# A change to a kernel

A Trainium2 kernel in raw Bass. Each change is traced through the code before it is run; then its result is given, and at the end why.

## The inputs

From the reference program:

~~~python
D_MODEL = 1024
BATCH = 1
SEQ = 1024
DEPTH = 1
DEC_BATCH = 1
DEC_SEQ = 64
PAST_LEN = 512
CHUNK = 64
D_MIX = D_MODEL
POOL_WINDOWS = (2, 4, 8, 16)
POOL_GROUPS = len(POOL_WINDOWS)
POOL_WIDTH = D_MIX // 2
POOL_GROUP_DIM = POOL_WIDTH // POOL_GROUPS
POOL_HIST = max(POOL_WINDOWS) - 1
SB_WIDTH = D_MIX - POOL_WIDTH
SB_HEAD_DIM = 64
SB_HEADS = SB_WIDTH // SB_HEAD_DIM
QBLOCK = 128
N_GROUPS = 4
EXPERTS_PER_GROUP = 4
N_EXPERTS = N_GROUPS * EXPERTS_PER_GROUP
TOP_K = 2
D_EXPERT = D_MODEL // 4
ALPHA = (2 * DEPTH) ** 0.25
BETA = (8 * DEPTH) ** -0.25
LN_EPS = 1e-5
kernel_name = "hybrid_pool_stickbreak_hmoe_stream_step"
_drawn_inputs = setup_inputs
def setup_inputs(seed: int = 0) -> dict:
    key = jax.random.key(seed)
    ks = jax.random.split(key, 24)
    def nrm(k, shape, scale=1.0):
        return jax.random.normal(k, shape, jnp.float32) * scale
    d = D_MODEL
    col_scale = jnp.concatenate([
        jnp.full((POOL_WIDTH,), BETA, jnp.float32),
        jnp.ones((2 * SB_WIDTH,), jnp.float32),
        jnp.full((SB_WIDTH,), BETA, jnp.float32)])
    return {
        'x_prompt': nrm(ks[0], (BATCH, SEQ, d)),
        'x_sample': nrm(ks[1], (DEC_BATCH, DEC_SEQ, d)),
        'c_prompt': nrm(ks[2], (BATCH, d)),
        'c_sample': nrm(ks[3], (DEC_BATCH, d)),
        'cache_k': nrm(ks[4], (DEPTH, DEC_BATCH, PAST_LEN, SB_HEADS, SB_HEAD_DIM)),
        'cache_v': nrm(ks[5], (DEPTH, DEC_BATCH, PAST_LEN, SB_HEADS, SB_HEAD_DIM), BETA),
        'state_pool': nrm(ks[6], (DEPTH, DEC_BATCH, POOL_HIST, POOL_WIDTH), BETA),
        'w_mod': nrm(ks[7], (DEPTH, d, 6 * d), 0.1 * d ** -0.5),
        'b_mod': nrm(ks[8], (DEPTH, 6 * d), 0.02),
        'w_in': nrm(ks[9], (DEPTH, d, POOL_WIDTH + 3 * SB_WIDTH), d ** -0.5) * col_scale,
        'w_pool': nrm(ks[10], (DEPTH, POOL_GROUPS, POOL_GROUP_DIM, POOL_GROUP_DIM), POOL_GROUP_DIM ** -0.5),
        'pool_scale': 1.0 + nrm(ks[11], (DEPTH, POOL_WIDTH), 0.1),
        'w_out': nrm(ks[12], (DEPTH, D_MIX, d), BETA * D_MIX ** -0.5),
        'ln1_g': 1.0 + nrm(ks[13], (DEPTH, d), 0.05),
        'ln1_b': nrm(ks[14], (DEPTH, d), 0.02),
        'ln2_g': 1.0 + nrm(ks[15], (DEPTH, d), 0.05),
        'ln2_b': nrm(ks[16], (DEPTH, d), 0.02),
        'w_group': nrm(ks[17], (DEPTH, d, N_GROUPS), d ** -0.5),
        'b_group': nrm(ks[18], (DEPTH, N_GROUPS), 0.01),
        'w_router': nrm(ks[19], (DEPTH, d, N_EXPERTS), d ** -0.5),
        'b_router': nrm(ks[20], (DEPTH, N_EXPERTS), 0.01),
        'w_up': nrm(ks[21], (DEPTH, N_EXPERTS, d, 2 * D_EXPERT), d ** -0.5),
        'w_down': nrm(ks[22], (DEPTH, N_EXPERTS, D_EXPERT, d), BETA * D_EXPERT ** -0.5),
    }
def setup_inputs(seed=0):
    import zlib
    import numpy as np
    out = dict(_drawn_inputs(seed))
    spreads = {}
    factors = {'cache_k': 5.884,
     'cache_v': 2.904,
     'state_pool': 3.453,
     'ln2_b': 2.859,
     'b_group': 6.268,
     'b_router': 26.479}
    for name, (base, spread) in spreads.items():
        noise = np.random.default_rng([zlib.crc32(name.encode()), seed]).standard_normal(out[name].shape)
        drawn = base * np.exp(spread * noise) if base else spread * noise
        out[name] = __import__('jax').numpy.asarray(drawn.astype(out[name].dtype))
    for name, factor in factors.items():
        out[name] = (out[name] * factor).astype(out[name].dtype)
    return out
~~~

## The kernel

This version passes the check below. Parts that the changes do not touch are left out, as marked.

~~~python
from contextlib import ExitStack, contextmanager
import concourse.bass as bass
from concourse import mybir
ALU = mybir.AluOpType
ACT = mybir.ActivationFunctionType
AX_X = mybir.AxisListType.X
F32 = mybir.dt.float32
F32R = mybir.dt.float32r
BF16 = mybir.dt.bfloat16
I32 = mybir.dt.int32
P = 128
D = 1024
KC = D // P
SEQ, DEC = 1024, 64
NT = SEQ + DEC
PT = SEQ // P
TILES = PT + 1
# ... lines 18 to 27 left out
HIST = 15
EPS = 1e-5
ALPHA = 2.0 ** 0.25
FC = 16
CH = [(0, 364), (364, 364), (728, 362)]
HALF = 728
GROUPS = [(0, 2), (2, 4), (4, 6), (6, 9)]
NG, EPG, NE = 4, 4, 16
DE = 256
SLOT_TILES = (2 * NT - NE) // P + NE
SLOT_TILES_MIN = -(-2 * NT // P)
# ... lines 39 to 45 stand in the diff
def one_room(nc, ctx, shape, *tensors):
# ... lines 47 to 55 left out
def rooms(nc, ctx, *tensors):
    out = []
    for n, (name, shape, dt) in enumerate(tensors):
        guard = nc.sbuf_tensor(name, shape, dt)
        if n < len(tensors) - 1:
            out.append(guard.__enter__())
            guard.__exit__(None, None, None)
        else:
            out.append(ctx.enter_context(guard))
    return out
class Tally:
    def __init__(self, sem):
        self.sem, self.n, self.turns = sem, 0, 0
# ... lines 69 to 77 left out
    before = {t: t.n for t in per}
# ... lines 79 to 86 left out
def build(nc, x_prompt, x_sample, c_prompt, c_sample, cache_k, cache_v, state_pool,
# ... lines 88 to 90 left out
    def dram(name, shape, dt=F32):
        return nc.dram_tensor(name, shape, dt, kind="Internal").ap()
# ... lines 93 to 99 stand in the diff
        ident = osb("ident", [P, P])
# ... lines 101 to 106 stand in the diff
                 osb("tri", [P, P], BF16), osb("ones", [P, P], BF16), osb("tokrow", [P, 1]), osb("tokcol", [P, TILES], BF16),
                 osb("spare_row", [P, 1])]
        with ExitStack() as mid:
            proj = mid.enter_context(nc.sbuf_tensor("proj", [P, FC, NT], F32))
            utail = mid.enter_context(nc.sbuf_tensor("utail", [P, 4, 2, HIST], F32))
# ... lines 112 to 116 left out
            vprev = mid.enter_context(nc.sbuf_tensor("vprev", [P, 4], F32))
# ... lines 118 to 127 stand in the diff
            w_pool, pool_scale, w_group, w_router, b_group, b_router, cache_v):
    with ExitStack() as ctx:
        def sb(name, shape, dt=F32):
            return ctx.enter_context(nc.sbuf_tensor(name, shape, dt))
        def sem(name):
            return ctx.enter_context(nc.semaphore(name))
# ... lines 134 to 142 left out
        bias = sb("bias", [P, 2, 2])
# ... lines 144 to 176 left out
        IDENT, MODB, CONSTS = 2, 4, 7
# ... lines 178 to 265 left out
            def then(ins):
                step.inc(ins)
                pool.wait_ge(pool_step, step.n)
# ... lines 269 to 456 left out
            def then(ins):
                step.inc(ins)
                dve.wait_ge(a_dve, step.now)
# ... lines 460 to 582 left out
ORDER = (PT,) + tuple(range(PT))
# ... lines 584 to 613 left out
POOL_BESIDE = {
    0: "w1:0 w2:0 w1:1 w2:1 w1:2 w2:2 w1:3 w2:3 w1:4 w2:4 w1:5 w2:5 w1:6 w2:6 w1:7 w2:7 w1:8 w2:8",
# ... lines 616 to 622 stand in the diff
    nu = len(units)
    with ExitStack() as ctx:
        def sb(name, shape, dt=F32):
            return ctx.enter_context(nc.sbuf_tensor(name, shape, dt))
        def sem(name):
            return ctx.enter_context(nc.semaphore(name))
# ... lines 629 to 639 left out
        zeros = sb("zeros", [P, P])
        vlast = sb("vlast", [P, 4, TILES])
# ... lines 642 to 648 stand in the diff
        hi_flat = hi_room[:, :, :].rearrange("p a b -> p (a b)")
# ... lines 650 to 672 left out
        tail_turned, tail_copied, dv_ready, old_ready, dv_turned, dv_copied = map(
            sem, ("tail_turned", "tail_copied", "dv_ready", "old_ready", "dv_turned", "dv_copied"))
# ... lines 675 to 681 stand in the diff
        mix_done, mix_copied, xb_loaded, b_dve = map(sem, ("mix_done", "mix_copied", "xb_loaded", "b_dve"))
        summed, squared, var_ready, rstd_ready = [
            [sem(f"{what}_{of}") for of in ("x1", "hn2")] for what in ("summed", "squared", "var_ready", "b_rstd_ready")]
        res_ready, x1_ready, hn2_ready, x1_stored, hn2_stored = map(
            sem, ("res_ready", "x1_ready", "hn2_ready", "x1_stored", "hn2_stored"))
        h_turned, h_copied, logits_done, logits_copied = map(sem, ("h_turned", "h_copied", "logits_done", "logits_copied"))
        POOL_PIECES = ((0, 512), (512, 512), (SEQ, DEC))
# ... lines 689 to 695 stand in the diff
        tail_bank = {step: n % 8 for n, step in enumerate(tail_steps)}
        def bank(step, n):
# ... lines 698 to 755 left out
        def _(pool):
            pool.memset(mask[:, :], 0.0).then_inc(b_const, 1)
            pool.wait_ge(b_const, 1)
            pool.affine_select(out=mask[:, 512 - P:512], in_=mask[:, 512 - P:512], compare_op=ALU.is_gt, fill=1.0, base=0,
                               pattern=[[-1, P]], channel_multiplier=1).then_inc(b_const, 1)
# ... lines 761 to 770 stand in the diff
            count_up(prio[:, :], [[-1, EPG]], EPG, 0)
            count_up(tiota[:, :], [[1, TC]], 0, 0)
# ... lines 773 to 777 left out
            pool.memset(ones[:, :], 1.0).then_inc(b_const, 1)
            pool.wait_ge(b_const, CONSTS + 1)
            pool.affine_select(out=tri[:, :], in_=ones[:, :], compare_op=ALU.is_gt, fill=0.0, base=0,
                               pattern=[[1, P]], channel_multiplier=-1)
            def power(of, n):
                r = rows(ORDER[n])
                pool.wait_ge(var_ready[of], n + 1)
# ... lines 785 to 791 stand in the diff
                for g in range(4):
                    mm = pe.transpose(psum[0:HIST, 4 + b, g * P:(g + 1) * P], utail[:, g, b, :], ident[:, :])
# ... lines 794 to 1041 left out
        def _(dve):
            step_ = Tally(b_dve)
            gained = {}
            def then(ins):
                step_.inc(ins)
                dve.wait_ge(b_dve, step_.n)
# ... lines 1048 to 1110 left out
            def centre(of, n):
                r = rows(ORDER[n])
                dve.tensor_scalar(mean[of][0:r, n:n + 1], sums[of][0:r, n:n + 1], -1.0 / D, None, ALU.mult)
                dve.tensor_scalar(mean32[of][0:r, n:n + 1], sums[of][0:r, n:n + 1], -1.0 / (32 * D), None, ALU.mult).then_inc(summed[of], 1)
# ... lines 1115 to 1159 left out
            for u in range(nu + LAG + 1):
# ... lines 1161 to 1170 left out
                for step, n in beside(DVE_BESIDE, u):
# ... lines 1172 to 1188 left out
                    elif step in ("B1", "B2"):
# ... lines 1190 to 1196 stand in the diff
            return ctx.enter_context(nc.sbuf_tensor(name, shape, dt))
        def sem(name):
            return ctx.enter_context(nc.semaphore(name))
        NW = 3
# ... lines 1201 to 1203 left out
        UP, DN = KC * 2 * DE, 2 * D
        WE = UP + DN
# ... lines 1206 to 1212 stand in the diff
        sg = sb("sg", [P, DE])
# ... lines 1214 to 1216 left out
        minus = sb("minus", [P, P], F32R)
# ... lines 1218 to 1231 left out
        gates = sb("gates", [P, TILES, 2])
# ... lines 1233 to 1239 stand in the diff
        sv = sb("sv", [P, TILES, NE])
        slotf = sb("slotf", [P, TILES, 2])
        slots = sb("slots", [P, TILES, 2], I32)
        posi = sb("posi", [P, TILES, 2], I32)
        sti = sb("sti", [P, TILES, 2], I32)
# ... lines 1245 to 1258 stand in the diff
        tab = sb("tab", [P, TC], I32)
# ... lines 1260 to 1266 left out
        ids = sb("ids", [P, TC], I32)
        idst = sb("idst", [P, 2], I32)
        idsy = sb("idsy", [P, 2], I32)
        spare = sb("spare", [P, P])
        sums = sb("sums", [P, TILES])
        mean = sb("mean", [P, TILES])
# ... lines 1273 to 1277 left out
        assert (NE - 2) % NW == 2 and (NE - 1) % NW == 0
# ... lines 1279 to 1293 stand in the diff
        down_loaded = [sem(f"down_loaded{s}") for s in range(NW)]
        first_hi, up_ready, down_ready = map(sem, ("first_hi", "up_ready", "down_ready"))
        gathered = [sem("gathered0"), sem("gathered1")]
        idst_ready = sem("idst_ready")
        minus_ready, x_turned, xh_copied, x_lowed, x_ready = map(sem, ("minus_ready", "x_turned", "xh_copied", "x_lowed", "x_ready"))
# ... lines 1299 to 1310 stand in the diff
        def wide(ap, n):
# ... lines 1312 to 1314 left out
        def _(sp):
            def tiles_to(e):
                return sp.value_load(cumi[0:1, e:e + 1], min_val=1, max_val=SLOT_TILES + 1)
            def load(e):
# ... lines 1319 to 1334 left out
                sp.dma_start(we_raw[:, at + UP:at + WE].rearrange("p (k n) -> p k n", k=2), dn).then_inc(down_loaded[s], 16)
# ... lines 1336 to 1341 left out
                load(e)
# ... lines 1343 to 1371 stand in the diff
                    sp.wait_ge(finished, j + 1)
                else:
                    sp.wait_ge(normed, TILES)
                sp.dma_start(dst, x1[j][0:rows(j)]).then_inc(out_stored2, 16)
            sp.wait_ge(out_stored2, 16 * TILES)
        @block.vector
        def _(dve):
            step = Tally(r_dve)
            def then(ins):
                step.inc(ins)
                dve.wait_ge(r_dve, step.n)
# ... lines 1383 to 1452 left out
            def split(e, n):
# ... lines 1454 to 1463 left out
                dve.tensor_tensor(we_lo[:, a:b], raw, we_hi[:, a:b].bitcast(F32), ALU.subtract).then_inc(ready, 1)
# ... lines 1465 to 1469 left out
            for n in range(3):
# ... lines 1471 to 1483 stand in the diff
            split(0, 0)
# ... lines 1485 to 1523 stand in the diff
            dve.wait_ge(normed, TILES - 1)
            dve.scalar_tensor_tensor(out=last[0:r], in0=last[0:r], scalar=rs[0:r, TILES - 1:TILES], in1=l2b[0:r],
                                     op0=ALU.mult, op1=ALU.add).then_inc(normed, 1)
        @block.gpsimd
# ... lines 1528 to 1541 stand in the diff
                    pool.wait_ge(x_turned, turned)
                pool.indirect_dma_start(xg[:, t % 2, :], None, hn2_d, bass.IndirectOffsetOnAxis(ids[:, t:t + 1], 0)).then_inc(gathered[t % 2], 16)
            def fetch(s, named):
# ... lines 1545 to 1554 stand in the diff
                if turned is not None:
                    pool.wait_ge(act_turned, turned)
                pool.wait_ge(act_mid, t + 1)
                pool.tensor_tensor(actv[:, :], sg[:, :], au[:, DE:2 * DE], ALU.mult).then_inc(act_ready, 1)
# ... lines 1559 to 1565 left out
            less = pool.value_load(ntile[0:1, 0:1], min_val=SLOT_TILES_MIN // 2 - 1, max_val=SLOT_TILES // 2 - 2)
            with pool.Fori(1, less + 1) as i:
# ... lines 1568 to 1589 stand in the diff
                pool.tensor_scalar(var[0:r, j:j + 1], var[0:r, j:j + 1], 1.0 / D, EPS, ALU.mult, ALU.add).then_inc(d_vare, 1)
                pool.wait_ge(d_vare, j + 1)
                pool.tensor_tensor(rs[0:r, j:j + 1], var[0:r, j:j + 1], mhalf[0:r, 0:1], ALU.pow).then_inc(d_rstd, 1)
            def offset(j):
                r = rows(j)
                pool.wait_ge(normed, j + 1)
                pool.tensor_tensor(x1[j][0:r], x1[j][0:r], l2b[0:r], ALU.add).then_inc(finished, 1)
            power(0)
            for j in range(1, TILES):
                power(j)
# ... lines 1600 to 1606 stand in the diff
                if e == 1:
                    act.wait_ge(r_shift, 2)
                    act.activation(l2[:, :, :], l2[:, :, :], ACT.Exp).then_inc(r_exp, 1)
                for n, (lo, hi, loaded) in enumerate(((0, UP // 2, up_loaded[e][0]), (UP // 2, UP, up_loaded[e][1]), (UP, WE, down_loaded[e]))):
                    if e * 3 + n < BY_ACT:
                        a, b = e * WE + lo, e * WE + hi
                        act.wait_ge(loaded, 16)
                        act.activation(we_hi[:, a:b], we_raw[:, a:b], ACT.Copy).then_inc(first_hi, 1)
# ... lines 1615 to 1634 left out
            def low_act(t):
                act.wait_ge(at_lowed, t + 1)
                src = psum[:, 3, 0:2 * P].rearrange("p (k c) -> p k c", c=P)
                act.activation(at_lo[:, :, :], src, ACT.Copy).then_inc(at_ready, 1)
            def swish(t, free):
                act.wait_ge(up_done, t + 2)
                if free is not None:
# ... lines 1642 to 1654 stand in the diff
            high_first(1)
# ... lines 1656 to 1667 left out
            less = act.value_load(ntile[0:1, 0:1], min_val=SLOT_TILES_MIN // 2 - 1, max_val=SLOT_TILES // 2 - 2)
            with act.Fori(1, less + 1) as i:
                for s in range(2):
# ... lines 1671 to 1673 left out
                    low_x(t + 1, 1 - s)
# ... lines 1675 to 1699 stand in the diff
                act.wait_ge(gained, j + 1)
                act.wait_ge(d_rstd, j + 1)
                act.activation(x1[j][0:r], x1[j][0:r], ACT.Copy, scale=rs[0:r, j:j + 1]).then_inc(normed, 1)
# ... lines 1703 to 1707 left out
        def _(pe):
# ... lines 1709 to 1720 left out
            def by_slot(bank, lo, hi):
                for t in range(TILES):
                    r = rows(t)
                    for c in range(2):
                        mm = pe.matmul(psum[:, bank, 0:(hi - lo) * TC], onp[0:r, t, c, :],
                                       ont[0:r, t, c, lo:hi, :].rearrange("p n t -> p (n t)"),
                                       start=(t == 0 and c == 0), stop=(t == PT and c == 1))
                mm.then_inc(r_counts, 1)
# ... lines 1729 to 1769 left out
            def places(t):
                both = pe.value_load(tab[0:1, bass.ds(t, 1)], min_val=0, max_val=4095)
                return [(v & 15, nc.s_assert_within(pe.snap(((v >> 4) & 3) * WE), 0, (NW - 1) * WE,
                                                    skip_runtime_bounds_check_because=MADE_SO)) for v in (both & 63, both >> 6)]
            def up(t, s, place, copied, between):
# ... lines 1775 to 1779 left out
                for k in range(KC):
                    if isinstance(t, int) and t == 0 and k % (KC // 2) == 0:
                        pe.wait_ge(x_ready, 1 + k // (KC // 2))
                    if k % (KC // 2) == 0:
                        pe.wait_ge(up_ready, e * 2 + (1 + k // (KC // 2)))
                    for x, w in ((x_hi, we_hi), (x_hi, we_lo), (x_lo, we_hi)):
                        mm = pe.matmul(psum[:, 2, :], x[:, s, k, :], w[:, bass.ds(at + k * 2 * DE, 2 * DE)],
                                       start=(k == 0 and x is x_hi and w is we_hi), stop=(k == KC - 1 and x is x_lo))
# ... lines 1788 to 1794 stand in the diff
                if copied is not None:
                    pe.wait_ge(y_copied, copied)
                for k in range(2):
                    for x, w in ((at_hi, we_hi), (at_hi, we_lo), (at_lo, we_hi)):
# ... lines 1799 to 1805 stand in the diff
# ... lines 1806 to 1817 left out
# ... lines 1818 to 1824 stand in the diff
            up(1, 1, second, 1, step1)
            down(0, first, None)
            less = pe.value_load(ntile[0:1, 0:1], min_val=SLOT_TILES_MIN // 2 - 1, max_val=SLOT_TILES // 2 - 2)
# ... lines 1828 to 1840 left out
            with pe.Fori(1, less + 1) as i:
                for s in range(2):
# ... lines 1843 to 1886 stand in the diff
_OUTS = [(1, SEQ, D), (1, DEC, D), (1, 1, SEQ, HEADS, DH), (1, 1, SEQ, HEADS, DH), (1, 1, HIST, 512),
# ... lines 1888 to 1898 left out
    for i, shape in enumerate(_OUTS):
# ... lines 1900 to 1903 left out
~~~

## The check

Each version is built for the chip and then run in the instruction-level simulator with its race detector on. The run must end, and the outputs must be finite and agree with the reference within bounds. A version can fail by a data race, a semaphore race, a deadlock, NaN or inf, wrong values, a read of memory that it has not written, or a refusal by the build. The simulator fills memory that was never written with NaN and refuses most reads of bytes that still belong to an earlier tile. The race detector takes semaphore waits and drains, with what follows from them, as order. Queue order serves between TensorE's matmuls and transposes, except in the row-tile case below; on another engine it does not order a compute instruction's write after an earlier compute instruction's read, whatever the distance. It also counts as data races, when nothing orders them, two engines on one PSUM bank and 32-partition quadrant, reads included; two matmuls from different row tiles of one tiling mode into one bank and quadrant; and two Pool instructions in which different Q7 cores both read or both write the same 16 partitions, the cores being counted from each operand's start partition. A wait on an engine's compute instruction covers its earlier compute instructions. Most reads of SBUF or PSUM bytes last written under another tensor's name are refused, padding included.

## Change 1, to the kernel above

~~~diff
--- before.py
+++ after.py
@@ -39,7 +39,7 @@
 NSLOT = SLOT_TILES * P
 NLOG = NG + NE
 TC = SLOT_TILES + 4
-FF_ROWS = NT + P
+LATE = 2
 MASKED = -1.0e30
 def rows(i):
     return P if i < PT else DEC
@@ -93,7 +93,7 @@
     mod_d = dram("mod_d", [2, NMOD])
     x1_d = dram("x1_d", [NT, D])
     hn2_d = dram("hn2_d", [NT + P, D])
-    ff_d = dram("ff_d", [2 * FF_ROWS, D])
+    ff_d = dram("ff_d", [NT + P, D])
     with ExitStack() as outer:
         def osb(name, shape, dt=F32):
             return outer.enter_context(nc.sbuf_tensor(name, shape, dt))
@@ -101,6 +101,7 @@
         psum = outer.enter_context(nc.psum_tensor("psum", [P, 8, 512], F32))
         logits = osb("logits", [P, TILES, NLOG])
         mhalf = osb("mhalf", [P, 16])
+        mean_x1 = mhalf[:, 1:1 + TILES]
         with nc.sbuf_tensor("exs", [P, 2, HIST + DEC], F32) as exs:
             pass
         fixed = [osb("prio", [P, EPG]), osb("tiota", [P, TC], BF16), osb("tstart", [P, TC]), osb("ciota", [P, P], BF16),
@@ -118,10 +119,10 @@
             block_a(nc, ident, mhalf, psum, proj, utail, exs, mod_d, x_prompt, x_sample, c_prompt,
                     c_sample, w_mod, b_mod, w_in, state_pool, old_room, cache_k, wp, psc, wgr, blog, vprev,
                     w_pool, pool_scale, w_group, w_router, b_group, b_router, cache_v)
-            block_b(nc, ident, mhalf, psum, proj, utail, logits, fixed, mod_d, x1_d, hn2_d, x_prompt,
+            block_b(nc, ident, mhalf, psum, proj, utail, logits, fixed, mean_x1, mod_d, x1_d, hn2_d, ff_d, x_prompt,
                     x_sample, cache_v, old_room, wp, psc, wgr, blog, vprev, w_out, ln1_g, ln1_b,
                     k_prompt, v_prompt, pool_prompt, k_sample, v_sample, pool_sample)
-        block_c(nc, ident, mhalf, psum, logits, fixed, mod_d, x1_d, hn2_d, ff_d, w_up, w_down, ln2_g, ln2_b,
+        block_c(nc, ident, mhalf, psum, logits, fixed, mean_x1, mod_d, x1_d, hn2_d, ff_d, w_up, w_down, ln2_g, ln2_b,
                 y_prompt, y_sample)
 def block_a(nc, ident, mhalf, psum, proj, utail, exs, mod_d, x_prompt, x_sample, c_prompt, c_sample,
             w_mod, b_mod, w_in, state_pool, stage, cache_k, wp, psc, wgr, blog, vprev,
@@ -616,7 +617,7 @@
 }
 def beside(table, u):
     return [(step.split(":")[0], int(step.split(":")[1])) for step in table.get(u, "").split()]
-def block_b(nc, ident, mhalf, psum, proj, utail, logits, fixed, mod_d, x1_d, hn2_d, x_prompt, x_sample,
+def block_b(nc, ident, mhalf, psum, proj, utail, logits, fixed, mean_x1, mod_d, x1_d, hn2_d, ff_d, x_prompt, x_sample,
             cache_v, old_room, wp, psc, wgr, blog, vprev, w_out, ln1_g, ln1_b,
             k_prompt, v_prompt, pool_prompt, k_sample, v_sample, pool_sample):
     units = attention_units()
@@ -642,7 +643,7 @@
         edge = sb("edge", [P, 4, 2])
         sums = [sb("sums_x1", [P, TILES]), sb("sums_hn2", [P, TILES])]
         mean32 = [sb("mean32_x1", [P, TILES]), sb("mean32_hn2", [P, TILES])]
-        mean = [sb("mean_x1", [P, TILES]), sb("mean_hn2", [P, TILES])]
+        mean = [sb("mean_res", [P, TILES]), mean_x1]
         var = [sb("var_x1", [P, TILES]), sb("var_hn2", [P, TILES])]
         rs = [sb("rs_x1", [P, TILES]), sb("rs_hn2", [P, TILES])]
         vT = proj[:, 12:16, :]
@@ -675,7 +676,7 @@
         wo_loaded = [sem("wo_loaded0"), sem("wo_loaded1")]
         wo_hi_ready, wo_split, mix_hi_ready, mix_lo_ready = map(sem, ("wo_hi_ready", "wo_split", "mix_hi_ready", "mix_lo_ready"))
         rows_in, g1_in, sc2_in = map(sem, ("rows_in", "g1_in", "sc2_in"))
-        b_const, spare_zeroed = map(sem, ("b_const", "spare_zeroed"))
+        b_const, rows_zeroed = map(sem, ("b_const", "rows_zeroed"))
         pool_mixed, pool_copied = map(sem, ("pool_mixed", "pool_copied"))
         z_done, stay_ready, left_ready, a_turned, aT_copied, pv_done, att_copied = map(
             sem, ("z_done", "stay_ready", "left_ready", "a_turned", "aT_copied", "pv_done", "att_copied"))
@@ -689,7 +690,7 @@
         gather_made = 1
         sample_units = sum(u[0] == PT for u in units)
         EVEN = 112
-        CACHE_LOADS, EARLY_STORES, CONSTS = 16 * 4, 16 * (TILES + 2), 5
+        CACHE_LOADS, EARLY_STORES, CONSTS = 16 * 4, 16 * (TILES + 2), 6
         ACT_TILES, DVE_TILES = TILES // 2, TILES - TILES // 2
         block = ctx.enter_context(nc.Block())
         tail_steps = beside(PE_BESIDE, nu + LAG)
@@ -761,10 +762,11 @@
             pool.memset(v_sh[0:1, 0, :], 0.0).then_inc(b_const, 1)
             pool.memset(zeros[:, :], 0.0).then_inc(b_const, 1)
             pool.memset(logits[:, PT, :], 0.0).then_inc(b_const, 1)
+            pool.memset(mean_x1[:, :], 0.0).then_inc(b_const, 1)
             pool.wait_ge(rows_in, 16 * 5)
             pool.wait_ge(b_const, CONSTS)
             pool.dma_start(hn2_d[NT:NT + P, :].rearrange("p (k n) -> p k n", n=P),
-                           zeros[:, None, :].broadcast_to([P, KC, P])).then_inc(spare_zeroed, 16)
+                           zeros[:, None, :].broadcast_to([P, KC, P])).then_inc(rows_zeroed, 16)
             prio, tiota, tstart, ciota, tri, ones, tokrow, tokcol, spare_row = fixed
             def count_up(dst, pattern, base, down):
                 pool.iota(dst, pattern, base=base, channel_multiplier=down, allow_small_or_imprecise_dtypes=True)
@@ -785,7 +787,11 @@
                 pool.tensor_tensor(rs[of][0:r, n:n + 1], var[of][0:r, n:n + 1], mhalf[0:r, 0:1], ALU.pow).then_inc(rstd_ready[of], 1)
             for step, n in beside(POOL_BESIDE, 0):
                 power(0 if step == "w1" else 1, n)
-            pool.wait_ge(spare_zeroed, 16)
+                if n == 0 and step == "w2":
+                    for dst in (ff_d[0:SEQ, :].rearrange("(p a) (b n) -> p (a b) n", p=P, n=P),
+                                ff_d[SEQ:NT, :].rearrange("(p a) (b n) -> p (a b) n", p=DEC, n=P)):
+                        pool.dma_start(dst, zeros[0:dst.shape[0], None, :].broadcast_to(list(dst.shape))).then_inc(rows_zeroed, 16)
+            pool.wait_ge(rows_zeroed, 48)
         @block.tensor
         def _(pe):
             for b in range(2):
@@ -1190,7 +1196,7 @@
                         shift_up(int(step[1]) - 1, n)
                     else:
                         copy_logits(n)
-def block_c(nc, ident, mhalf, psum, logits, fixed, mod_d, x1_d, hn2_d, ff_d, w_up, w_down, ln2_g, ln2_b,
+def block_c(nc, ident, mhalf, psum, logits, fixed, mean_x1, mod_d, x1_d, hn2_d, ff_d, w_up, w_down, ln2_g, ln2_b,
             y_prompt, y_sample):
     with ExitStack() as ctx:
         def sb(name, shape, dt=F32):
@@ -1206,7 +1212,9 @@
         we_rows, we_hi = one_room(nc, ctx, [P, NW * WE], ("we_rows", F32), ("we_hi", F32R))
         we_raw, we_lo = one_room(nc, ctx, [P, NW * WE], ("we_raw", F32), ("we_lo", F32R))
         xg = sb("xg", [P, 2, D])
-        x_parts = sb("x_parts", [P, 4, KC, P], F32R)
+        late_y, x_parts = rooms(nc, ctx, ("late_y", [P, 4, D], F32), ("x_parts", [P, 4, KC, P], F32R))
+        late_hi = [x_parts[:, 2 + k].rearrange("p k c -> p (k c)") for k in range(LATE)]
+        late_lo = [x_parts[:, k].rearrange("p k c -> p (k c)") for k in range(LATE)]
         x_hi, x_lo = x_parts[:, 0:2], x_parts[:, 2:4]
         onp, yst = rooms(nc, ctx, ("onp", [P, TILES, 2, P], BF16), ("yst", [P, 2, D], F32))
         au = sb("au", [P, 2 * DE])
@@ -1233,7 +1241,16 @@
         gate_parts = [sb(f"gate_part{n}", [P, TILES, 2], BF16) for n in range(3)]
         both = sb("both", [P, TILES, NE], BF16)
         prio, tiota, tstart, ciota, tri, ones, tokrow, tokcol, spare_row = fixed
-        one_row = sb("one_row", [1, P])
+        late_ids = sb("late_ids", [P, LATE], I32)
+        late_gate = sb("late_gate", [P, LATE])
+        late_idf = sb("late_idf", [P, LATE])
+        late_own = sb("late_own", [P, LATE])
+        late_other = sb("late_other", [P, LATE])
+        late_at = sb("late_at", [P, LATE, TILES])
+        late_sum = sb("late_sum", [P, LATE])
+        late_mean = sb("late_mean", [P, LATE])
+        from_x1 = sb("from_x1", [P, TILES])
+        alpha = sb("alpha", [P, P])
         needi = sb("needi", [P, NE], I32)
         cum = sb("cum", [P, NE])
         base = sb("base", [P, NE])
@@ -1245,14 +1262,8 @@
         posb = sb("posb", [P, TILES, 2], BF16)
         stb = sb("stb", [P, TILES, 2], BF16)
         ahead = sb("ahead", [P, TILES, 2], BF16)
-        odd = sb("odd", [P, TILES, 2], I32)
-        upper = sb("upper", [P, TILES, 2])
-        upshift = sb("upshift", [P, TILES, 2], BF16)
-        shift_row = sb("shift_row", [P, TC])
-        idsf = sb("idsf", [P, TC])
-        out_ids = sb("out_ids", [P, TC], I32)
-        ont = sb("ont", [P, TILES, 2, 7, TC], BF16)
-        onf = ont[:, :, :, 6, :]
+        ont, late_places = rooms(nc, ctx, ("ont", [P, TILES, 2, 6, TC], BF16), ("late_places", [P, LATE, TILES, P], F32R))
+        onf = ont[:, :, :, 5, :]
         cmp = xg[:, 0, 0:TC * NE].rearrange("p (t e) -> p t e", e=NE)
         gslot = sb("gslot", [P, TC])
         texpf = sb("texpf", [P, TC])
@@ -1279,15 +1290,15 @@
         def tiles_in(buf, slot, n):
             return [buf[:, slot * WE + q * D:slot * WE + (q + 1) * D] for q in range(n)]
         x1 = tiles_in(we_raw, 1, 6) + tiles_in(we_rows, 1, 6)[3:]
-        l2g_row = tiles_in(we_rows, 1, 1)[0][0:1, :]
-        ff_low = tiles_in(we_raw, 2, 6) + tiles_in(we_rows, 2, 3)
-        l2b, g2s, g2p = tiles_in(we_rows, 2, 6)[3:]
-        ff_up = tiles_in(we_raw, 0, 6) + tiles_in(we_rows, 0, 3)
+        g2p, g2s, l2g = tiles_in(we_rows, 1, 3)
+        ff = tiles_in(we_raw, 2, 6) + tiles_in(we_rows, 2, 3)
+        l2b = tiles_in(we_rows, 2, 4)[3]
+        late_scale = [xg[:, k, :] for k in range(LATE)]
+        LATE_BANK = (4, 6)
         def pair(bank):
             return psum[:, bank:bank + 2, :].rearrange("p b n -> p (b n)")
-        l2g = pair(0)
-        def both_of(j):
-            return pair((4, 2, 6)[j % 3])
+        def sum_of(j):
+            return pair((0, 4, 2, 6)[j % 4])
         r_const, r_dve, r_exp, r_shift, r_both, r_counts = map(sem, ("r_const", "r_dve", "r_exp", "r_shift", "r_both", "r_counts"))
         oneh_ready, tables_ready, ids_ready = map(sem, ("oneh_ready", "tables_ready", "ids_ready"))
         up_loaded = [[sem(f"up_loaded{s}_{half}") for half in range(2)] for s in range(NW)]
@@ -1299,12 +1310,13 @@
         up_done, au_copied, act_mid, act_ready = map(sem, ("up_done", "au_copied", "act_mid", "act_ready"))
         act_turned, ah_copied, at_lowed, at_ready = map(sem, ("act_turned", "ah_copied", "at_lowed", "at_ready"))
         down_done, y_copied, ff_complete = map(sem, ("down_done", "y_copied", "ff_complete"))
-        scattered = [sem("scattered0"), sem("scattered1")]
+        scattered = sem("scattered")
         FF_GROUPS = ((0, 1), (1, 3), (3, 6), (6, TILES))
         ff_in = [sem(f"ff_in{n}") for n in range(len(FF_GROUPS))]
         ff_group = [n for n, (lo, hi) in enumerate(FF_GROUPS) for _ in range(lo, hi)]
-        x1_in, out_stored2, low_in = map(sem, ("x1_in", "out_stored2", "low_in"))
-        rows3_in, tail_sums = map(sem, ("rows3_in", "tail_sums"))
+        x1_in, l2b_in, out_stored2, tail_sums = map(sem, ("x1_in", "l2b_in", "out_stored2", "tail_sums"))
+        late_named, last_down, late_ready = map(sem, ("late_named", "last_down", "late_ready"))
+        ROWS_IN = 16 * (TILES + 3)
         rows_cleared = sem("rows_cleared")
         d_sum, d_mean, d_var, d_vare, d_rstd, gained, normed, finished = map(
             sem, ("d_sum", "d_mean", "d_var", "d_vare", "d_rstd", "gained", "normed", "finished"))
@@ -1343,29 +1355,18 @@
             sp.wait_ge(down_ready, last_slot + 1)
             sp.wait_ge(down_done, tiles_to(last_slot))
             sp.wait_ge(r_counts, 2)
-            sp.dma_start(l2g_row, ln2_g[0:1, :]).then_inc(x1_in, 16)
             for j in range(TILES):
                 sp.dma_start(x1[j][0:rows(j)], x1_d[j * P:j * P + rows(j), :]).then_inc(x1_in, 16)
+            sp.dma_start(g2p, mod_d[0, 5 * D:6 * D].partition_broadcast(P)).then_inc(x1_in, 16)
+            sp.dma_start(g2s, mod_d[1, 5 * D:6 * D].partition_broadcast(P)).then_inc(x1_in, 16)
+            sp.dma_start(l2g, ln2_g[0].partition_broadcast(P)).then_inc(x1_in, 16)
             sp.wait_ge(down_ready, last_slot + 2)
             sp.wait_ge(down_done, tiles_to(last_slot + 1))
-            sp.dma_start(g2p, mod_d[0, 5 * D:6 * D].partition_broadcast(P)).then_inc(rows3_in, 16)
-            sp.dma_start(l2b, ln2_b[0].partition_broadcast(P)).then_inc(rows3_in, 16)
-            sp.dma_start(g2s[0:DEC], mod_d[1, 5 * D:6 * D].partition_broadcast(DEC)).then_inc(rows3_in, 16)
-            def load_ff(half, n):
-                for j in range(*FF_GROUPS[n]):
-                    dst, at = (ff_up if half else ff_low)[j], half * FF_ROWS + j * P
-                    done = low_in if n < 2 and half == 0 else ff_in[n]
-                    sp.dma_start(dst[0:rows(j)], ff_d[at:at + rows(j), :]).then_inc(done, 16)
             sp.wait_ge(ff_complete, 1)
-            load_ff(0, 0)
-            load_ff(0, 1)
-            sp.wait_ge(ff_complete, 2)
-            sp.wait_ge(down_ready, NE)
-            load_ff(1, 0)
-            load_ff(1, 1)
-            for n in (2, 3):
-                load_ff(0, n)
-                load_ff(1, n)
+            for j in range(TILES):
+                if j == 3:
+                    sp.dma_start(l2b, ln2_b[0].partition_broadcast(P)).then_inc(l2b_in, 16)
+                sp.dma_start(ff[j][0:rows(j)], ff_d[j * P:j * P + rows(j), :]).then_inc(ff_in[ff_group[j]], 16)
             for j in range(TILES):
                 dst = y_prompt[0, j * P:(j + 1) * P, :] if j < PT else y_sample[0]
                 if j < TILES - 1:
@@ -1471,13 +1472,6 @@
                 then(dve.tensor_copy(gate_parts[n][:, :, :], gates[:, :, :]))
                 if n < 2:
                     then(dve.tensor_tensor(gates[:, :, :], gates[:, :, :], gate_parts[n][:, :, :], ALU.subtract))
-            then(dve.tensor_scalar(odd[:, :, :], sti[:, :, :], 1, None, ALU.bitwise_and))
-            for c in range(2):
-                last = dve.tensor_tensor(upper[:, :, c], slotf[:, :, c], slotf[:, :, 1 - c], ALU.is_gt)
-            then(last)
-            then(dve.tensor_tensor(upper[:, :, :], upper[:, :, :], odd[:, :, :], ALU.subtract))
-            then(dve.tensor_scalar(upshift[:, :, :], upper[:, :, :], float(FF_ROWS), None, ALU.mult))
-            dve.tensor_tensor(ont[:, :, :, 5, :], onf, upshift[:, :, :, None].broadcast_to(full + [TC]), ALU.mult)
             for n in range(3):
                 last = dve.tensor_tensor(ont[:, :, :, 2 + n, :], onf, gate_parts[n][:, :, :, None].broadcast_to(full + [TC]), ALU.mult)
             last.then_inc(oneh_ready, 1)
@@ -1485,39 +1479,68 @@
             split(0, 1)
             split(0, 2)
             dve.wait_ge(r_counts, 3)
-            dve.wait_ge(r_const, 4)
-            then(dve.tensor_tensor(idsf[:, :], psum[:, 7, 3 * TC:4 * TC], shift_row[:, :], ALU.add))
-            dve.tensor_tensor(out_ids[:, :], idsf[:, :], ids[:, :], ALU.add)
             dve.tensor_reduce(gslot[:, :], psum[:, 7, 0:3 * TC].rearrange("p (n t) -> p t n", n=3), AX_X, ALU.add).then_inc(ids_ready, 1)
             for e in range(1, NE):
                 for n in range(3):
                     split(e, n)
+            def scale_late():
+                dve.wait_ge(late_named, 2 * LATE + 1)
+                dve.tensor_scalar(from_x1[:, :], mean_x1[:, :], ALPHA, None, ALU.mult)
+                then(dve.tensor_copy(late_idf[:, :], late_ids[:, :]))
+                then(dve.tensor_scalar(late_idf[:, :], late_idf[:, :], -float(NT), None, ALU.add))
+                then(dve.tensor_scalar(late_other[:, :], late_idf[:, :], -float(DEC), None, ALU.is_ge))
+                then(dve.tensor_tensor(late_other[:, :], late_other[:, :], late_gate[:, :], ALU.mult))
+                then(dve.tensor_tensor(late_own[:, :], late_gate[:, :], late_other[:, :], ALU.subtract))
+                for k in range(LATE):
+                    last = dve.tensor_scalar(late_at[:, k, :], tokcol[:, :], -1.0, late_idf[:, k:k + 1], ALU.mult, ALU.add)
+                then(last)
+                for k in range(LATE):
+                    dve.tensor_tensor(late_places[:, k], ciota[:, None, :].broadcast_to([P, TILES, P]),
+                                      late_at[:, k, :, None].broadcast_to([P, TILES, P]), ALU.is_equal)
+                dve.wait_ge(x1_in, ROWS_IN)
+                for k in range(LATE):
+                    last = dve.tensor_scalar(late_scale[k], g2s, late_other[:, k:k + 1], None, ALU.mult)
+                then(last)
+                for k in range(LATE):
+                    last = dve.scalar_tensor_tensor(out=late_scale[k], in0=g2p, scalar=late_own[:, k:k + 1], in1=late_scale[k],
+                                                    op0=ALU.mult, op1=ALU.add)
+                then(last)
+            def keep_late(k):
+                y = late_y[:, k, :]
+                dve.wait_ge(last_down, k + 1)
+                then(dve.scalar_tensor_tensor(out=y, in0=pair(LATE_BANK[k]), scalar=1.0, in1=late_scale[k],
+                                              op0=ALU.mult, op1=ALU.mult, accum_out=late_sum[:, k:k + 1]))
+                then(dve.tensor_scalar(late_mean[:, k:k + 1], late_sum[:, k:k + 1], -1.0 / D, None, ALU.mult))
+                dve.tensor_scalar(late_hi[k], y, late_mean[:, k:k + 1], None, ALU.add).then_inc(late_ready, 1)
+                dve.wait_ge(late_ready, 2 * k + 1)
+                dve.scalar_tensor_tensor(out=late_lo[k], in0=y, scalar=late_mean[:, k:k + 1], in1=late_hi[k].bitcast(F32),
+                                         op0=ALU.add, op1=ALU.subtract).then_inc(late_ready, 1)
             def add_up(j):
                 r = rows(j)
-                y = both_of(j)[0:r]
-                dve.wait_ge(tail_sums, j + 2)
-                then(dve.tensor_tensor(y, y, (g2p if j < PT else g2s)[0:r], ALU.mult))
-                dve.scalar_tensor_tensor(out=x1[j][0:r], in0=x1[j][0:r], scalar=ALPHA, in1=y,
-                                         op0=ALU.mult, op1=ALU.add, accum_out=sums[0:r, j:j + 1]).then_inc(d_sum, 1)
-            def centre(j):
-                r = rows(j)
+                lo, hi = FF_GROUPS[ff_group[j]]
+                dve.wait_ge(ff_in[ff_group[j]], 16 * (hi - lo))
+                dve.scalar_tensor_tensor(out=sum_of(j)[0:r], in0=ff[j][0:r], scalar=1.0, in1=(g2p if j < PT else g2s)[0:r],
+                                         op0=ALU.mult, op1=ALU.mult, accum_out=sums[0:r, j:j + 1]).then_inc(d_sum, 1)
                 dve.wait_ge(d_sum, j + 1)
-                dve.tensor_scalar(mean[0:r, j:j + 1], sums[0:r, j:j + 1], -1.0 / D, None, ALU.mult).then_inc(d_mean, 1)
+                dve.scalar_tensor_tensor(out=mean[0:r, j:j + 1], in0=sums[0:r, j:j + 1], scalar=-1.0 / D,
+                                         in1=from_x1[0:r, ORDER.index(j):ORDER.index(j) + 1],
+                                         op0=ALU.mult, op1=ALU.add).then_inc(d_mean, 1)
             def gain(j):
                 r = rows(j)
                 dve.wait_ge(d_mean, j + 1)
                 dve.wait_ge(d_var, j + 1)
-                dve.scalar_tensor_tensor(out=x1[j][0:r], in0=x1[j][0:r], scalar=mean[0:r, j:j + 1], in1=l2g[0:r],
+                dve.scalar_tensor_tensor(out=x1[j][0:r], in0=sum_of(j)[0:r], scalar=mean[0:r, j:j + 1], in1=l2g[0:r],
                                          op0=ALU.add, op1=ALU.mult).then_inc(gained, 1)
-            dve.wait_ge(x1_in, 16 * (1 + TILES))
-            dve.wait_ge(rows3_in, 48)
-            dve.wait_ge(tail_sums, 1)
+            scale_late()
+            keep_late(0)
+            add_up(0)
+            keep_late(1)
+            add_up(1)
+            add_up(2)
             for j in range(TILES):
-                add_up(j)
-                centre(j)
-                if j >= 1:
-                    gain(j - 1)
-            gain(TILES - 1)
+                gain(j)
+                if j + 3 < TILES:
+                    add_up(j + 3)
             last, r = x1[TILES - 1], rows(TILES - 1)
             dve.wait_ge(gained, TILES)
             dve.wait_ge(d_rstd, TILES)
@@ -1528,14 +1551,8 @@
         def _(pool):
             pool.memset(spare[:, :], 0.0).then_inc(r_const, 1)
             pool.wait_ge(r_const, 1)
-            for half in range(2):
-                pool.memset(shift_row[:, half:TC:2], float(FF_ROWS * half)).then_inc(r_const, 1)
-                at = NT + half * FF_ROWS
-                pool.dma_start(ff_d[at:at + P, :].rearrange("p (k n) -> p k n", n=P),
-                               spare[:, None, :].broadcast_to([P, KC, P])).then_inc(scattered[half], 16)
-            pool.memset(one_row[:, :], 1.0).then_inc(r_const, 1)
-            pool.wait_ge(scattered[0], 16)
-            pool.wait_ge(scattered[1], 16)
+            pool.dma_start(ff_d[NT:NT + P, :].rearrange("p (k n) -> p k n", n=P),
+                           spare[:, None, :].broadcast_to([P, KC, P])).then_inc(scattered, 16)
             pool.wait_ge(ids_ready, 1)
             def fetch_first(t, turned):
                 if turned is not None:
@@ -1545,10 +1562,12 @@
                 pool.wait_ge(idst_ready, named)
                 pool.sem_inc(rows_cleared, 1)
                 pool.indirect_dma_start(xg[:, s, :], None, hn2_d, bass.IndirectOffsetOnAxis(idst[:, s:s + 1], 0)).then_inc(gathered[s], 16)
-            def scatter(t, s):
+            def scatter(t, s, done):
+                pool.wait_ge(scattered, done)
                 pool.wait_ge(y_copied, t + 1)
                 pool.sem_inc(rows_cleared, 1)
-                pool.indirect_dma_start(ff_d, bass.IndirectOffsetOnAxis(idsy[:, s:s + 1], 0), yst[:, s, :], None).then_inc(scattered[s], 16)
+                pool.indirect_dma_start(ff_d, bass.IndirectOffsetOnAxis(idsy[:, s:s + 1], 0), yst[:, s, :], None,
+                                        compute_op=ALU.add).then_inc(scattered, 16)
             def gate_act(t, turned):
                 pool.wait_ge(au_copied, t + 1)
                 pool.tensor_tensor(sg[:, :], au[:, 0:DE], sg[:, :], ALU.mult).then_inc(act_mid, 1)
@@ -1568,22 +1587,18 @@
                 for s in range(2):
                     t = i * 2 + s
                     fetch(1 - s, t - 1)
-                    scatter(t - 2, s)
+                    scatter(t - 2, s, i * 32 + 16 * s - 16)
                     gate_act(t, t)
-            scatter(less * 2, 0)
+            scatter(less * 2, 0, less * 32 + 16)
             gate_act(less * 2 + 2, less * 2 + 2)
-            scatter(less * 2 + 1, 1)
-            gate_act(less * 2 + 3, less * 2 + 3)
-            scatter(less * 2 + 2, 0)
-            pool.wait_ge(scattered[0], less * 16 + 48)
-            pool.wait_ge(scattered[1], less * 16 + 32)
-            pool.sem_inc(ff_complete, 1)
-            scatter(less * 2 + 3, 1)
             pool.wait_ge(gathered[0], less * 16 + 48)
             pool.wait_ge(gathered[1], less * 16 + 32)
-            pool.wait_ge(scattered[1], less * 16 + 48)
+            pool.sem_inc(late_named, 1)
+            scatter(less * 2 + 1, 1, less * 32 + 32)
+            gate_act(less * 2 + 3, less * 2 + 3)
+            pool.wait_ge(scattered, less * 32 + 48)
             pool.sem_inc(ff_complete, 1)
-            pool.wait_ge(rows3_in, 48)
+            pool.wait_ge(l2b_in, 16)
             def power(j):
                 r = rows(j)
                 pool.wait_ge(d_var, j + 1)
@@ -1600,7 +1615,8 @@
                 offset(j - 1)
         @block.scalar
         def _(act):
-            act.activation(minus[:, :], ident[:, :], ACT.Copy, scale=-1.0).then_inc(minus_ready, 1)
+            act.activation(minus[:, :], ident[:, :], ACT.Copy, scale=-1.0)
+            act.activation(alpha[:, :], ident[:, :], ACT.Copy, scale=ALPHA).then_inc(minus_ready, 1)
             act.wait_ge(r_shift, 1)
             act.activation(gex[:, :, :], gsh[:, :, :], ACT.Exp).then_inc(r_exp, 1)
             for e in range(FIRST):
@@ -1642,13 +1658,13 @@
                     act.wait_ge(act_ready, free)
                 act.activation(sg[:, :], psum[:, 2, 0:DE], ACT.Sigmoid)
                 act.activation(au[:, :], psum[:, 2, :], ACT.Copy).then_inc(au_copied, 1)
-            def copy_y(t, s, free, banks=4):
+            def copy_y(t, s, free):
                 at = slice(t, t + 1) if isinstance(t, int) else bass.ds(t, 1)
                 if free is not None:
-                    act.wait_ge(scattered[s], free)
-                act.activation(idsy[:, s:s + 1], out_ids[:, at], ACT.Copy)
+                    act.wait_ge(scattered, free)
+                act.activation(idsy[:, s:s + 1], ids[:, at], ACT.Copy)
                 act.wait_ge(down_done, t + 2)
-                act.activation(yst[:, s, :], pair(banks), ACT.Copy, scale=gslot[:, at]).then_inc(y_copied, 1)
+                act.activation(yst[:, s, :], pair(4), ACT.Copy, scale=gslot[:, at]).then_inc(y_copied, 1)
             def name_rows(t, s):
                 act.activation(idst[:, s:s + 1], ids[:, bass.ds(t, 1)], ACT.Copy).then_inc(idst_ready, 1)
             high_first(0)
@@ -1675,25 +1691,27 @@
                     high_act(t - 1)
                     low_act(t - 1)
                     swish(t, t)
-                    copy_y(t - 1, 1 - s, i * 16 + 16 * s)
+                    copy_y(t - 1, 1 - s, i * 32 + 16 * s - 16)
             t = less * 2 + 2
             high_x(t + 1, 1)
             low_x(t + 1, 1)
+            for k in range(LATE):
+                act.activation(late_ids[:, k:k + 1], ids[:, bass.ds(t + k, 1)], ACT.Copy).then_inc(late_named, 1)
+                act.activation(late_gate[:, k:k + 1], gslot[:, bass.ds(t + k, 1)], ACT.Copy).then_inc(late_named, 1)
             high_act(t - 1)
             low_act(t - 1)
             swish(t, t)
-            copy_y(t - 1, 1, less * 16 + 16)
+            copy_y(t - 1, 1, less * 32 + 16)
             high_act(t)
             low_act(t)
             swish(t + 1, t + 1)
             high_act(t + 1)
             low_act(t + 1)
-            copy_y(t, 0, less * 16 + 32)
-            copy_y(t + 1, 1, less * 16 + 32, 6)
             def spread(j):
                 r = rows(j)
                 act.wait_ge(d_mean, j + 1)
-                act.activation(ff_low[j][0:r], x1[j][0:r], ACT.Square, bias=mean[0:r, j:j + 1],
+                act.wait_ge(tail_sums, j + 1)
+                act.activation(ff[j][0:r], sum_of(j)[0:r], ACT.Square, bias=mean[0:r, j:j + 1],
                                accum_out=var[0:r, j:j + 1]).then_inc(d_var, 1)
             def normalise(j):
                 r = rows(j)
@@ -1788,7 +1806,7 @@
                     if k == KC - 1:
                         mm.then_inc(up_done, 1)
                     between(k)
-            def down(t, place, copied, banks=4):
+            def down(t, place, copied, banks=4, done=down_done):
                 e, at = place
                 pe.wait_ge(at_ready, t + 1)
                 pe.wait_ge(down_ready, e + 1)
@@ -1799,7 +1817,7 @@
                         for half in range(2):
                             mm = pe.matmul(psum[:, banks + half, :], x[:, k, :], w[:, bass.ds(at + (UP + k * D + half * 512), 512)],
                                            start=(k == 0 and x is at_hi and w is we_hi), stop=(k == 1 and x is at_lo))
-                mm.then_inc(down_done, 1)
+                mm.then_inc(done, 1)
             def step0(k):
                 if k == 4:
                     turn_x(1, 1, 16, 2)
@@ -1818,7 +1836,7 @@
             lower_first(0)
             lower_first(1)
             pe.wait_ge(oneh_ready, 2)
-            by_slot(7, 2, 6)
+            by_slot(7, 2, 5)
             first, second = places(1)
             up(0, 0, first, None, step0)
             turn_x(2, 0, 32, 3)
@@ -1843,44 +1861,33 @@
                     tile(i * 2 + s, s, i * 16 + 16 * (s + 1))
             tile(less * 2 + 2, 0, less * 16 + 32)
             tile(less * 2 + 3, 1, None)
-            def half_row(row, banks, half):
-                return pe.matmul(banks[:, half * 512:half * 512 + 512], one_row[:, :], row[:, half * 512:half * 512 + 512],
-                                 start=True, stop=True)
-            def keep_busy(bank, n):
+            def keep_busy(n, columns):
                 for _ in range(n):
-                    pe.matmul(psum[:, bank, 0:P], ident[:, :], ident[:, :], start=True, stop=True)
+                    mm = pe.matmul(psum[:, 2, 0:columns], ident[:, :], ident[:, None, :].broadcast_to([P, columns // P, P]),
+                                   start=True, stop=True)
+                return mm
             turn_act(less * 2 + 3, less * 2 + 3)
-            pe.wait_ge(x_ready, less * 2 + 5)
-            keep_busy(0, 2)
+            keep_busy(2, P).then_inc(last_down, 1)
             lower_act(less * 2 + 3)
-            keep_busy(0, 4)
-            down(less * 2 + 3, places(less * 2 + 4)[0], None, 6)
-            pe.wait_ge(x1_in, 16 * (1 + TILES))
-            pe.wait_ge(x_ready, less * 2 + 5)
-            keep_busy(0, 10)
-            half_row(l2g_row, l2g, 0)
-            half_row(l2g_row, l2g, 1).then_inc(tail_sums, 1)
-            def put(j, ff):
+            keep_busy(1, 512)
+            down(less * 2 + 3, places(less * 2 + 4)[0], None, LATE_BANK[1], last_down)
+            pe.wait_ge(late_ready, 1)
+            pe.matmul(psum[:, 3, :], minus[:, :], late_hi[0][:, 0:512], start=True, stop=True)
+            pe.wait_ge(x1_in, ROWS_IN)
+            for j in range(TILES):
                 r = rows(j)
+                pe.wait_ge(d_sum, j + 1)
                 for half in range(2):
-                    mm = pe.matmul(both_of(j)[0:r, half * 512:half * 512 + 512], ident[0:r, 0:r], ff[j][0:r, half * 512:half * 512 + 512],
-                                   start=(ff is ff_low), stop=(ff is ff_up))
-                return mm
-            pe.wait_ge(low_in, 48)
-            pe.wait_ge(y_copied, less * 2 + 3)
-            put(0, ff_low)
-            pe.wait_ge(au_copied, less * 2 + 4)
-            pe.wait_ge(at_ready, less * 2 + 4)
-            put(1, ff_low)
-            pe.wait_ge(y_copied, less * 2 + 4)
-            put(2, ff_low)
-            for j in range(TILES):
-                group, (lo, hi) = ff_group[j], FF_GROUPS[ff_group[j]]
-                pe.wait_ge(ff_in[group], 16 * (hi - lo) * (1 if group < 2 else 2))
-                if j >= 3:
-                    pe.wait_ge(d_sum, j - 2)
-                    put(j, ff_low)
-                put(j, ff_up).then_inc(tail_sums, 1)
+                    cols = slice(half * 512, half * 512 + 512)
+                    pe.matmul(sum_of(j)[0:r, cols], alpha[0:r, 0:r], x1[j][0:r, cols], start=False, stop=False, skip_group_check=True)
+                for k in range(LATE):
+                    for n, part in enumerate((late_hi[k], late_lo[k])):
+                        pe.wait_ge(late_ready, 2 * k + n + 1)
+                        for half in range(2):
+                            cols = slice(half * 512, half * 512 + 512)
+                            mm = pe.matmul(sum_of(j)[0:r, cols], late_places[:, k, j, 0:r], part[:, cols], start=False,
+                                           stop=(k == LATE - 1 and n == 1), skip_group_check=True)
+                mm.then_inc(tail_sums, 1)
 _INS = ["x_prompt", "x_sample", "c_prompt", "c_sample", "cache_k", "cache_v", "state_pool",
         "w_mod", "b_mod", "w_in", "w_pool", "pool_scale", "w_out", "ln1_g", "ln1_b", "ln2_g", "ln2_b",
         "w_group", "b_group", "w_router", "b_router", "w_up", "w_down"]
~~~

### Trace

1. Hunks in order.
   - `FF_ROWS` gives way to `LATE = 2`, and `ff_d` shrinks to `[NT + P, D]`.
   - `mean_x1` becomes `mhalf[:, 1:10]` and is passed to both blocks.
   - Block b: `mean[1]` is `mean_x1`, with one more memset and `CONSTS` 6. Two DMAs zero `ff_d`, and Pool waits `rows_zeroed` 48.
   - Block c memory: rooms `late_y`/`x_parts` and `ont`/`late_places`, small late tensors, `alpha`, and a new layout of the gain rows. `sum_of(j)` uses bank pairs 0, 4, 2, 6.
   - Semaphores: a single `scattered`, plus `late_named`, `last_down`, `late_ready`, `l2b_in`.
   - SP: new loads. DVE: `upshift` removed; `scale_late`, `keep_late` and a new `add_up` added.
   - Pool: accumulating scatters in a chain. ACT: late ids and gates. PE: `by_slot(7, 2, 5)` and a new tail on banks 2, 3 and the four pairs.

2. `mean_x1` in block b. Pool memsets it, and DVE `centre` of hn2 writes it. Can DVE write first? The second centring follows x1's rstd from `power(0, n)`, which Pool issues after `pool.wait_ge(b_const, CONSTS)`. The increments are mask, affine_select, `v_sh`, `zeros`, `logits` and `mean_x1`, which is 6. The values are -mean(x1), stored in ORDER columns. `mean_x1` times ALPHA, read as `from_x1[.., ORDER.index(j)]`, then gives the right total mean. Closed.

3. Zeroing `ff_d`. The first view is p=128, a=8, b=8, so [128, 64, 128]. The second is [64, 8, 128] with `zeros[0:64]`. Increments are 16 + 32 = 48, which matches the wait. Rows NT to NT+127 are zeroed in block c with `scattered` 16. Every row exists before an accumulate reads it.

4. Scatter chain. Accumulates on the same bytes may not overlap one another, per the Trainium skill's DMA page. Trip i=1: t=2 waits 16, t=3 waits 32. Trip i=2 waits 48 and 64. At i=less the last wait is 32·less. After the loop come waits of 32·less+16 and 32·less+32, and the final wait is 32·less+48 = 16 + 16·(2·less+2). Each scatter starts only after all earlier ones have landed. A tile holds one expert, so token rows do not repeat inside a DMA. Closed.

5. `last_down` replaces `down_done` for the last tile. Could SP's `down_done >= tiles_to(last_slot + 1)` hang? `down(t)` brings `down_done` to t+2, since `copy_y` waits t+2, so the maximum is 2·less+4. Experts 14 and below end before the last tile whenever expert 15 has a token, which these router inputs give. No hang follows from this count.

6. `late_scale` overwrites `xg`. Pool's `late_named` increment follows the full `gathered` waits. ACT's four follow `high_x(t + 1, 1)`, after the transposes. DVE waits 2·2+1 = 5. Both the gathers and the PE reads are covered. `ROWS_IN` = 16·12 = 192 equals nine x1 loads plus three rows.

7. `late_y` and `x_parts` share bytes. `late_y[:, k]` covers `x_parts[:, k]`, which is `late_lo[k]`; `late_hi[k]` is `x_parts[:, 2 + k]`. The low write is in place over `y`, element by element, after the high part is out. `late_y` is written before it is read under its own name. `keep_late(0)` waits `last_down` 1, after tile 2·less+3's up on PE. `late_places` replaces `ont` (9216 B over 7776 B) after `r_counts` 3. Closed.

8. DVE seeds PSUM and PE adds with `start=False`. By the Trainium skill's PSUM page, DVE writes set no written-bits, so they must already be set across each bank. Banks 4, 5 and 6, 7 got full 512-column downs. Bank 2: `keep_busy(2, P)` leaves bits only on 128 columns, then `keep_busy(1, 512)` sets all of them. Bank 3: the activation turn uses 256 columns, and `pe.matmul(psum[:, 3, :], minus[:, :], late_hi[0][:, 0:512], start=True...)` sets all 512. For banks 0 and 1 the last users are in left-out lines. So the bank 3 matmul is not idle: it has to come before the seed of j=2.

9. Is that matmul ordered before the seed? `sum_of(2)` is `pair(2)`, banks 2 and 3, all 128 partitions. PE's sequence is the last `down` with `last_down` reaching 2, then `pe.wait_ge(late_ready, 1)`, the bank 3 matmul with no increment, `x1_in`, then the j loop. DVE's sequence is `keep_late(0)`, `add_up(0)`, `keep_late(1)`, `add_up(1)`, `add_up(2)`.
   - `keep_late(1)` waits `last_down` 2. That increment sits on an instruction before the bank 3 matmul, so it does not cover it.
   - `add_up(0..2)` wait `ff_in`, which comes from SP after `ff_complete`. That comes from Pool after `scattered`, and no link needs the bank 3 matmul.
   - Their `d_sum` waits concern DVE's own increments.
   - The first PE increment after the matmul is `tail_sums`. It reaches DVE through ACT's `d_var` in `gain(0)`, which is issued after `add_up(2)`.

   The reverse order is missing too: the matmul waits only `late_ready` 1, which precedes `add_up(2)`. PE writes bank 3 and DVE writes bank 3, and nothing orders them.

10. Neighbouring banks. `add_up(0)` on banks 0, 1 follows `late_named`, after ACT's `low_x`. `add_up(1)` on 4, 5 follows DVE's own waited read and `last_down` 2. `add_up(3)` on 6, 7 follows `keep_late(1)`, also waited. Bank 2's `keep_busy` precedes `last_down` 2. `add_up(4)` follows `gain(0)`. Only bank 3 is open.

11. Remaining places. `l2b` reaches DVE through Pool's `l2b_in` wait and `d_rstd`. `alpha` is covered by `minus_ready`. The spare slots' places fall on columns 64 and up of tile 8, outside `0:r`. `keep_busy` passes a [P, n, P] moving operand with a matching element count; the Trainium skill does not say that this is refused.

12. Weighing: the counts, aliases and scatter chain close. The unordered pair on PSUM bank 3 exists on every schedule by semaphores, whatever the usual timing, and a detector that takes only waits and drains, with what follows from them, as order should report it. The forecast is a data race between the warm-up matmul into bank 3 and the DVE write of `sum_of(2)`.

Verdict before the run: it fails with a data race (chance of passing: 8 in 100).

### Result

The version failed with a data race.

~~~text
PsumBankConflict: PSUM bank conflict (core 0): DVE WRITE(psum) and the earlier PE WRITE(psum) both use PSUM bank 3, partitions 0-31, and nothing orders them: the earlier instruction is PE instruction #4050 and engine DVE is only synchronized with PE instructions through #4049.
Prior Instruction I-8205 :  PE Matmult wait:S[late_ready]>=1 out=[dt.float32@psum_set+1536:[[4096, 128], [1, 512]]] in=[dt.float32r@x_parts_set+2048:[[4096, 128], [1, 512]], dt.float32r@minus_set:[[128, 128], [1, 128]]] start_tensor_calc=True stop_tensor_calc=True tile_size=(128, 128) tile_position=(0, 0) 
Current Instruction I-6408 : DVE TensorScalarPtr wait:S[ff_in1]>=32 out=[dt.float32@psum_set+1024:[[4096, 128], [1, 1024]], dt.float32@sums_set+2:[[9, 128], [1, 1]]] in=[dt.float32@we_raw_set+14336:[[18432, 128], [1, 1024]], 1, dt.float32@we_rows_set+6144:[[18432, 128], [1, 1024]]] op0=AluOpType.mult reverse0=False op1=AluOpType.mult reverse1=False apply_transpose=False is_tensor_scalar_addr=False is_scalar_tensor_tensor=True is_tensor_tensor_scan=False negate_second_output=False  update:S[d_sum]++1
~~~

## Trying a fix

Step 9 found this. I-8205 is its bank 3 matmul, PE #4050. I-6408 is `add_up(2)`, with `ff_in1` at 32 and sums column 2. `last_down` 2 reaches only #4049. The matmul needs its own increment, awaited by DVE before `add_up(2)`.

~~~diff
--- before.py
+++ after.py
@@ -1537,4 +1537,5 @@
             keep_late(1)
             add_up(1)
+            dve.wait_ge(last_down, LATE + 1)
             add_up(2)
             for j in range(TILES):
@@ -1873,5 +1874,5 @@
             down(less * 2 + 3, places(less * 2 + 4)[0], None, LATE_BANK[1], last_down)
             pe.wait_ge(late_ready, 1)
-            pe.matmul(psum[:, 3, :], minus[:, :], late_hi[0][:, 0:512], start=True, stop=True)
+            pe.matmul(psum[:, 3, :], minus[:, :], late_hi[0][:, 0:512], start=True, stop=True).then_inc(last_down, 1)
             pe.wait_ge(x1_in, ROWS_IN)
             for j in range(TILES):
~~~

`last_down` 3 is reached only when the bank 3 matmul completes, so the DVE seed follows it and finds its written-bits set. The matmul needs `late_ready` 1 from `keep_late(0)`, already issued, so no cycle forms. The third increment follows the two that earlier waits count. Values and races in the later tail, which this fault hid, are the remaining risk; the traced counts and aliases close there. Chance of passing: 82 in 100.

The patched version passed the check.

The run confirms that the increment on the bank 3 matmul, awaited before `add_up(2)`, closes the reported race, and that no second failure was hidden behind it in the simulator; the patched version was not run on a chip. The patch cures the fault. It gives up only the freedom of `add_up(2)` to start before that matmul ends, and `keep_late(1)` still waits only for the final `down`. The printed code shows no other place to mend.

## Why change 1 failed

The check and the Trainium skill's PSUM page decide it: two engines on one bank and quadrant need an order. Before the change, DVE wrote a sum pair only after `dve.wait_ge(tail_sums, j + 2)`, behind PE's own adds, and `keep_busy` used bank 0. On a chip an overlap raises `PSUM_COLLISION`, and a late matmul would overwrite the seed. In the simulator's run the matmul came first, as the message's word "earlier" shows, but nothing guarantees that order on a chip (not run).

The trace in hindsight. The forecast was right, and by the real cause. Step 9 decided it, and it holds. Step 8 explained why the order matters, since the matmul sets bits that the `start=False` adds need.

Step 5 leaned on a guess about the router inputs, and on left-out lines for `last_slot`. Step 4's claim of unrepeated rows and step 11's spare columns rest on left-out table code. Step 8 left banks 0 and 1 to left-out lines. The patched version leaves the final `down` on `last_down`, so its pass bears out step 5's claim of no hang for the checked inputs. It keeps the other parts too and passes, which settles the `keep_busy` operand for the build and the numerical doubts for this simulator run only.

To carry over. When a tail reuses PSUM banks and a dummy matmul prepares their written-bits before another engine seeds them, check that the increment the seeding engine waits on sits on that matmul or on a later compute instruction or drain of its engine, not on the instruction before it.
